# A change to a kernel

A Trainium2 kernel in raw Bass. Each change is traced through the code before it is run; then its result is given, and at the end why.

## The inputs

From the reference program:

~~~python
D_MODEL = 1024
BATCH = 1
SEQ = 256
DEPTH = 2
GRID_W = 64
CTX_LEN = 256
N_EVEN = (DEPTH + 1) // 2
N_ODD = DEPTH // 2
D_FF = 4 * D_MODEL
NORM_EPS = 1e-6
NEG_INF = -1e30
FNET_GROUPS = 8
FNET_GROUP_W = 64
FNET_W = FNET_GROUPS * FNET_GROUP_W
SSD_HEAD_DIM = 64
SSD_HEADS = 24
SSD_GROUPS = 4
SSD_HPG = SSD_HEADS // SSD_GROUPS
SSD_STATE = 128
SSD_INNER = SSD_HEADS * SSD_HEAD_DIM
SSD_CONV_DIM = SSD_INNER + 2 * SSD_GROUPS * SSD_STATE
SSD_CONV_W = 5
SSD_CHUNK = 128
EVEN_IN = FNET_W + SSD_INNER + SSD_CONV_DIM + 2 * SSD_HEADS
EVEN_MIX = FNET_W + SSD_INNER
HEAD_DIM = 64
WIN_Q_HEADS = 8
WIN_KV_HEADS = 2
WIN_GQA = WIN_Q_HEADS // WIN_KV_HEADS
WIN_RADIUS = 128
WIN_BLOCK = 128
NA_HEADS = 8
NA_ROWS = 8
NA_COLS = 16
ODD_IN = (WIN_Q_HEADS + 2 * WIN_KV_HEADS) * HEAD_DIM + 3 * NA_HEADS * HEAD_DIM
ODD_MIX = (WIN_Q_HEADS + NA_HEADS) * HEAD_DIM
ROPE_THETA = 10000.0
kernel_name = "hybrid_fourier_ssd_window_na_prefix_trunk"
~~~

The reference program's inputs, by name, type and shape:

~~~text
x: float32 [1, 256, 1024]
c: float32 [1, 1024]
ctx: float32 [1, 256, 1024]
c_ctx: float32 [1024]
w_mod: float32 [2, 1024, 6144]
b_mod: float32 [2, 6144]
norm_mix_g: float32 [2, 1024]
norm_ff_g: float32 [2, 1024]
w_ff1: float32 [2, 1024, 4096]
w_ff2: float32 [2, 4096, 1024]
w_in_even: float32 [1, 1024, 4656]
conv_w: float32 [1, 5, 2560]
conv_b: float32 [1, 2560]
dt_bias: float32 [1, 2, 24]
a_log: float32 [1, 2, 24]
d_skip: float32 [1, 24]
ssd_norm_g: float32 [1, 1536]
w_out_even: float32 [1, 2048, 1024]
w_in_odd: float32 [1, 1024, 2304]
q_norm_win: float32 [1, 64]
k_norm_win: float32 [1, 64]
sink_win: float32 [1, 8]
q_norm_na: float32 [1, 64]
k_norm_na: float32 [1, 64]
rpb_na: float32 [1, 8, 15, 31]
w_out_odd: float32 [1, 1024, 1024]
~~~

## The kernel

This version passes the check below. Parts that the changes do not touch are left out, as marked.

~~~python
import math
from contextlib import ExitStack
import concourse.bass as bass
from concourse import mybir
import numpy as np
ALU = mybir.AluOpType
ACT = mybir.ActivationFunctionType
AX = mybir.AxisListType.X
F32 = mybir.dt.float32
F32R = mybir.dt.float32r
P = 128
D = 1024
SEQ = 256
CTX = 256
T = SEQ + CTX
NCH = T // P
KT = D // P
NMOD = 6 * KT
D_FF = 4 * D
EPS = 1e-6
NEG = -1e30
GRID_W = 64
FN_W = 512
FN_T = FN_W // P
G = 4
R = 6
HD = 64
GX = R * HD
XT = GX // P
NS = 128
NH = G * R
INNER = NH * HD
COL_Z = FN_W
COL_X = COL_Z + INNER
COL_B = COL_X + INNER
COL_C = COL_B + G * NS
COL_DT = COL_C + G * NS
CONV_T = (INNER + 2 * G * NS) // P
CONV_W = 5
PADW = SEQ + CONV_W - 1
RING = 4
AHEAD = 2
LEAD = 3
FF_CHUNKS = D_FF // D
QUADS = 4
# ... lines 46 to 52 left out
MOD_AFTER = (0, 2, 4, 6, 8, 10, 11, 12)
MOD_ROW, MOD_COL, MOD_ADD = 13, 14, 15
B_GEMM = (0, 1)
B_TR = 2
B_AUX = (3, 7)
B_SEG = 4
B_Y = 6
SCAN_F = (2, 3, 0, 1)
SCAN_B = (3, 2, 1, 0)
STATES = [("f", 2), ("b", 3), ("f", 3), ("b", 2), ("f", 0), ("b", 1)]
NQ = 16
NKH = 10
ODD = ([("qn", i, 768 + P * i, SEQ) for i in range(4)] + [("kn", i, 1280 + P * i, T) for i in range(4)]
# ... lines 66 to 115 left out
ATTN = [(t, par, qt) for t in range(8) for par in range(2) for qt in range(2)]
N_VEC = 16
C0_W = 6 * P + 2 * P + 4 * SEQ + 2 * QUADS
C1_W = 2 * SEQ + 4 * P + 2 * P + SEQ + P
def script():
    s = [("vecs",)]
    pending, due = [], []
    def unit_done():
        for d in due:
            d[0] -= 1
        while due and due[0][0] <= 0:
            s.append(due.pop(0)[1])
    def mods(g, k):
        s.append(("mu", g, k))
        unit_done()
        if k == KT - 1:
            due.extend([[1, ("mrow", g)], [2, ("mcol", g)]])
    for k in range(KT):
        mods(0, k)
        if k >= 2:
            s.append(("xin", k - 2))
    s += [("xin", KT - 2), ("mrow", 0), ("xin", KT - 1), ("mcol", 0), ("prime",)]
    due.clear()
    s.append(("norm", 0, "mix"))
    def gemm(kind, i):
        for t in pending:
            s.append(("silu" if ("taps", t) in s else "taps", t))
        s.append(("gemm", kind, i))
        pending[:] = [t for t in pending if ("silu", t) not in s]
        unit_done()
        if kind == "conv":
            pending.append(i)
    rest = [(g, k) for g in range(1, MG0) for k in range(KT)]
    dft = {2: [("dtraw",)], 3: [("dtcol",)], 4: [("dtcum",)], 6: [("dftw", 0)], 7: [("dfts", 0), ("dftw", 1)], 8: [("dfts", 1), ("dftw", 2)]}
    for n, (kind, t) in enumerate([("conv", t) for t in conv_tiles(0)] + [("fn", t) for t in range(FN_T)]):
        gemm(kind, t)
# ... lines 152 to 163 left out
        def some():
            if fill:
                if fill[-1] == ("outA", 0):
                    s.append(("mixsplit", 0))
                gemm(*fill.pop())
# ... lines 169 to 219 left out
                    s.append(("osplit", i // 4))
    for m in range(KT):
        gemm("outO", m)
    s += [("norm", 1, "ff"), ("mlp", 1), ("out",)]
    return s
def mlp_plan(layer):
    g = [("ff1", m) for m in range(KT)] + [("ff2", m) for m in range(KT)]
    plan = []
    for n, q in enumerate(g):
        plan.append(q)
        if layer == 0 and n in MOD_AFTER:
            plan.append(("mod", MOD_AFTER.index(n)))
    return plan
def conv_tiles(g):
    return [12 + g, 16 + g] + [XT * g + i for i in range(XT)]
def trunk(nc, x, c, ctx, c_ctx, w_mod, b_mod, norm_mix_g, norm_ff_g, w_ff1, w_ff2, w_in_even, w_dt, conv_w,
          conv_b, dt_bias, a_log, d_skip, ssd_norm_g, w_out_even, w_in_odd, q_norm_win, k_norm_win,
          sink_win, q_norm_na, k_norm_na, rpb_na, w_out_odd, consts0, consts1, out):
    steps = script()
    def tile_of(w, t):
        return w[bass.ds(t, 1)].rearrange("t p k n -> (t p) k n")
    def mod_rows(layer, k, col, width):
        return w_mod[layer][P * k:P * k + P, bass.ds(col, width)]
    def source(kind, i):
        if kind == "fn":
            return tile_of(w_in_even, i)
        if kind == "z":
            return tile_of(w_in_even, COL_Z // P + i)
        if kind == "conv":
            return tile_of(w_in_even, COL_X // P + i)
        if kind in ("outA", "outB"):
            return tile_of(w_out_even, KT * (kind == "outB") + i)
        if kind == "outO":
            return tile_of(w_out_odd, i)
        return tile_of(w_in_odd, {o[:2]: o[2] for o in ODD}[(kind, i)] // P)
    unit, jobs, filled_by, freed_by, free_before = {}, {}, {}, {}, {}
    n_gemm = n_aux = n_sq = n_var = n_h = n_mix = 0
    seen = {}
    in_full = {b: 0 for b in range(8)}
    in_free = {b: 0 for b in range(8)}
    last = {}
    consumed = []
    def job(key, bank, freed=None, filled=None, n=1):
        if not filled:
            in_full[bank] += n
        if not freed:
            in_free[bank] += n
        jobs[key] = (bank, in_full[bank] - n + 1)
        filled_by[key] = filled or (f"full{bank}", jobs[key][1])
        freed_by[key] = freed or (f"free{bank}", in_free[bank])
        free_before[key] = last.get(bank)
        last[bank] = freed_by[key]
    for st in steps:
        k = st[0]
        nk = seen[k] = seen.get(k, 0) + 1
        if k == "mu":
            if st[2] == 0:
                job(("mrow", st[1]), (B_AUX[1], B_SEG)[st[1] % 2], filled=("mu_used", KT * (st[1] + 1)), freed=("row_done", st[1] + 1))
        elif k == "mcol":
            job(st, B_TR, filled=("mcol_done", st[1] + 1), freed=("modc_done", st[1] + 1))
        elif k == "gemm":
            unit[st] = len(consumed)
            kind = {"fn": "uf_done", "conv": "pad_done", "z": "gate_done", "v": "vT_done"}.get(st[1])
            if kind:
                nk = seen[kind] = seen.get(kind, 0) + 1
            elif st[1][:3] == "out":
                kind, nk = "h_done", n_h + 1
                n_h += 1
            else:
                kind, nk = "sq_done", n_sq + 1
                n_sq += 1
            b = B_GEMM[n_gemm % 2]
            job(st, b, freed=(kind, nk))
            consumed.append(filled_by[st])
            n_gemm += 1
        elif k == "mlp":
            unit[st] = len(consumed)
            assert n_gemm % 2 == 0
            n_h += FF_CHUNKS * KT
            for i, b in enumerate(B_GEMM):
                job(st + (b,), b, freed=("h_done", n_h - 1 + i), n=FF_CHUNKS * KT)
            if st[1] == 0:
                job(st + ("mrow",), B_AUX[1], filled=("mu_used", (MG0 + MG1) * KT), freed=("row_done", MG0 + MG1))
                job(st + ("mcol",), B_TR, filled=("mcol_done", MG0 + MG1), freed=("modc_done", MG0 + MG1))
            consumed += [None] * (FF_CHUNKS * 2 * KT - 4) + [(f"full{b}", in_full[b] - i) for i in (1, 0) for b in B_GEMM]
        elif k == "vecs":
            for q in range(4):
                job(st + (q,), B_TR, freed=("vt_done", 4) if q == 3 else None)
        elif k == "xin":
            n_h += 1
            job(st, (B_TR, B_Y)[st[1] % 2], freed=("h_done", n_h))
        elif k == "norm":
            n_sq += 1
            n_var += 1
            job(st, B_AUX[0], freed=("var_done", n_var))
        elif k == "dtraw":
            job(st, B_AUX[0], freed=("dtrow_done", 1))
        elif k == "dtcol":
            job(st, B_AUX[0], freed=("dtv_done", 1))
        elif k == "dtcum":
            job(st, B_AUX[0], freed=("dtx_done", 2))
            job(st + ("tot",), B_AUX[0], freed=("dtx_done", 3))
        elif k == "dftw":
            for q in range(2):
                job(st + (q,), B_AUX[0], freed=("vf_done", 2 * st[1] + q + 1))
        elif k == "dfts":
            n_mix += 1
            job(st, B_TR, freed=("mix_done", n_mix))
        elif k == "toks":
            job(st, (B_TR, B_Y)[nk % 2], freed=("xdt_done", nk))
        elif k == "yt":
            job(st, B_TR)
        elif k == "ynorm":
            n_mix += XT
        elif k == "vtok":
            job(st, B_TR, freed=("vtok_done", nk))
        elif k in ("state", "cb", "ysum", "hstat"):
            n_var += k in ("ysum", "hstat")
            job(st, B_AUX[n_aux % 2], freed={"state": ("ent_done", nk), "ysum": ("var_done", n_var),
                                             "hstat": ("var_done", n_var)}.get(k))
            n_aux += 1
        elif k == "seg":
            job(st, B_SEG, freed=("seg_done", nk))
        elif k == "y":
            job(st + ("d",), B_Y, freed=("y_done", nk))
            for q, none in (("f", SCAN_F[0]), ("b", SCAN_B[0])):
                if st[2] != none:
                    job(st + (q,), B_AUX[n_aux % 2])
                    n_aux += 1
        elif k == "rot":
            job(st, B_Y)
        elif k == "dup":
            job(st + (0,), B_TR, freed=("kd_done", 1))
            job(st + (1,), B_TR, freed=("kd_done", 2))
        elif k == "S":
            job(st, B_GEMM[st[1] % 2])
        elif k == "PT":
            job(st, B_AUX[0] if st[1] % 2 else B_SEG, freed=("pT_done", st[1] + 1))
        elif k == "O" and st[1] % 4 == 0:
            t = st[1] // 4
            job(("Opair", t), (B_Y, B_AUX[1])[t % 2], freed=("split_done", 5 * KT + t + 1), filled=("pv_done", 4 * t + 4))
        elif k == "out":
            for q in range(4):
                job(st + (q,), (B_TR, B_Y)[q % 2], freed=(("finv_done", "fin_done")[q % 2], q // 2 + 1))
    steps_of = lambda kind: [q for q in steps if q[0] == kind]
    gemms = steps_of("gemm")
    n_even = sum(g[1] in ("conv", "fn", "z", "outA", "outB") for g in gemms)
    loads = {("prime",): gemms[:LEAD], ("mlp", 0): gemms[n_even:n_even + LEAD]}
    for i, g in enumerate(gemms):
        loads[g] = gemms[i + LEAD:i + LEAD + 1] if (i < n_even) == (i + LEAD < n_even) else []
    with ExitStack() as stack:
        at = [16512]
        def place(name, shape, dt=F32, offset=None):
            size = 4 * int(np.prod(shape[1:]))
            if offset is None:
                offset = at[0]
                at[0] += (size + 31) // 32 * 32
            assert offset + size <= 229344, (name, offset, size)
            return nc.alloc_sbuf_tensor_at(name, shape, dt, offset=offset)
        hT = place("hT", [P, KT, T])
        a_hi = place("a_hi", [P, KT, T], F32R)
        a_lo = place("a_lo", [P, KT, T], F32R)
        raw_at = at[0]
        raw = place("raw", [P, RING, KT, P])
        w_hi = place("w_hi", [P, RING, KT, P], F32R)
        w_lo = place("w_lo", [P, RING, KT, P], F32R, offset=raw_at)
        c0 = place("c0", [P, C0_W])
        vt = place("vt", [P, 3, P])
        bc = place("bc", [P, P])
        mod = place("mod", [P, 2, NMOD, 2])
        coefA = place("coefA", [P, KT, 2])
        silc = place("silc", [P, KT, 2])
        sil32 = place("sil32", [P, KT, 32])
        mrow = place("mrow", [P, MI0 * P])
        dsk = place("dsk", [P, NH // 2])
        nega = place("nega", [P, 2 * NH])
        eps = place("eps", [P, 8])
        out_at = at[0]
        mixF = place("mixF", [P, 2 * KT, T])
        region = at[0]
        b_hi = place("b_hi", [P, KT, T], F32R)
        b_lo = place("b_lo", [P, KT, T], F32R)
        sq = place("sq", [P, 2, T])
        nt = place("nt", [P, 2, T])
        u32 = place("u32", [P, 2, T])
        hr = place("hr", [P, 2, T])
        hq = place("hq", [P, 2, T])
        top = at[0]
        vrow = place("vrow", [P, 3, P], offset=out_at)
        rowv = place("rowv", [1, P], offset=out_at + 1536)
        sct = place("sct", [P, KT, 2], offset=out_at + 2048)
        mring = place("mring", [P, MR0, QUADS * MI0 * P], offset=out_at + 8192)
        xload = place("xload", [P, NCH, D], offset=region)
        at[0] = region
        xbc = place("xbc", [P, 2, 5, T])
        gate = place("gate", [P, XT, T])
        btok = place("btok", [P, NCH, NS])
        xdt = place("xdt", [P, 2, NCH, GX])
        xw = place("xw", [P, 2, GX])
        hent_at = at[0]
        hent = place("hent", [P, 2, NCH - 1, GX])
        ey = place("ey", [P, 2, R, P])
        rr = place("rr", [P, R, P])
        cbm = place("cbm", [P, 2, P])
        ycomb = place("ycomb", [P, 2, GX])
        cpad = place("cpad", [P, 2, 2, PADW])
        cacc = place("cacc", [P, 2, T])
        cth = place("cth", [P, T])
        dts = {n: place("dt_" + n, [P, NCH, 2 * NH]) for n in ("dt", "dta", "ea", "dte", "tot")}
        zt = place("zt", [P, T])
        o = hent_at
        wdt = place("wdt", [P, KT, 2 * NH], offset=o)
        wdt_hi = place("wdt_hi", [P, KT, 2 * NH], F32R, offset=o + 1536)
        wdt_lo = place("wdt_lo", [P, KT, 2 * NH], F32R, offset=o + 3072)
        dtrow = place("dtrow", [2 * NH, T], offset=o + 6912)
        dts["tmp"] = place("dt_tmp", [P, NCH, 2 * NH], offset=o + 4608)
        dts["t2"] = place("dt_t2", [P, NCH, 2 * NH], offset=o + 5376)
        dts["t3"] = place("dt_t3", [P, NCH, 2 * NH], offset=o + 6144)
        o = region + 2 * 5 * T * 4 + XT * T * 4 + NCH * NS * 4
        uf = place("uf", [P, 2, T], offset=o)
        vf = place("vf", [P, NCH, 2 * P], offset=o + 4096)
        at[0] = out_at
        c1 = place("c1", [P, C1_W])
        qT = place("qT", [P, 8, SEQ])
        kT = place("kT", [P, 5, T])
        kdup = place("kdup", [P, 2, T])
        vtok = place("vtok", [P, NCH, 5 * P])
        at[0] = max(at[0], region + 2 * 16384)
        at[0] = max(at[0], top)
        vT = place("vT", [P, T])
        rp = place("rp", [P, 2, SEQ])
        sm = place("sm", [P, 8, 2])
        bias = place("bias", [P, 2, 8, SEQ], offset=region + 16384)
        prob = place("prob", [P, 2, T], offset=region + 32768 + 4096)
        pT = place("pT", [P, 2, T], offset=region + 32768 + 8192)
        fin = place("fin", [P, 2, D], offset=out_at)
        ident, tle, tge, tgt, tlt, ones = (c0[:, P * i:P * i + P] for i in range(6))
        pick = c0[:, C0_W - 2 * QUADS:C0_W]
        dftw = c0[:, 6 * P:8 * P]
        dfts = c0[:, 8 * P:8 * P + 4 * SEQ].rearrange("p (k c l) -> p k c l", k=2, c=2)
        cw = 0
        cuts = {}
        for name, w in (("cos", SEQ), ("sin", SEQ), ("perm", P), ("dup0", P), ("dup1", P), ("heads", P),
                        ("win", 2 * P), ("nam", SEQ), ("flip", P)):
            cuts[name] = c1[:, cw:cw + w]
            cw += w
        bmod1 = vt[:, 0, NMOD:2 * NMOD]
        bmodT = vt[:, 0, 0:2 * NMOD].rearrange("p (l f) -> p l f", l=2)
        gmixT = vt[:, 0, 96:112].rearrange("p (l f) -> p l f", l=2)
        gffT = vt[:, 0, 112:128].rearrange("p (l f) -> p l f", l=2)
        convwT = vt[:, 1, 0:100].rearrange("p (k t) -> p k t", k=CONV_W)
        convbT = vt[:, 1, 100:120]
        gssdT = vt[:, 2, 0:12]
        g_q = {"qw": 28, "kw": 29, "qn": 30, "kn": 31}
        ps = stack.enter_context(nc.psum_tensor("ps", [P, 8, 512], F32))
        sem = lambda n: stack.enter_context(nc.semaphore(n))
        bank_full = [sem(f"bank_full{b}") for b in range(8)]
        bank_free = [sem(f"bank_free{b}") for b in range(8)]
        raw_in = [sem(f"raw_in{i}") for i in range(RING)]
        mod_in = [sem(f"mod_in{i}") for i in range(MR0)]
        names = ("dtrow_done acc_sq tmp_sq mu_used row_done mcol_done modc_done sil_done hi_done lo_done c0_in c1_in vec_in wdt_in bias_in dve_seq act_seq consts_set vt_done "
                 "silc_done th0_done h_done sq_done var_done rstd_done nt_done u_done split_done coef_done "
                 "wdthi_done wdtlo_done dtv_done dte_done dtln_done dt_done dtx_done uf_done vf_done pad_done acc_done "
                 "th_done xbc_done xdt_done xw_done ent_done rr_done seg_done g_done y_done zt_done gate_done gated "
                 "ysq_done mix_done mixhi_done hr_done hq_done hidhi_done hid_done qraw_done qn_done rope_done "
                 "vT_done vtok_done kd_done bias_done max_done exp_done rs_done prob_done pT_done pv_done ohi_done "
                 "fin_done finv_done out_in").split()
        S = {n: sem(n) for n in names}
        (dtrow_done, acc_sq, tmp_sq, mu_used, row_done, mcol_done, modc_done, sil_done, hi_done, lo_done, c0_in, c1_in, vec_in, wdt_in, bias_in, dve_seq, act_seq,
         consts_set, vt_done, silc_done, th0_done, h_done, sq_done, var_done, rstd_done, nt_done,
         u_done, split_done, coef_done, wdthi_done, wdtlo_done, dtv_done, dte_done, dtln_done, dt_done, dtx_done,
         uf_done, vf_done, pad_done, acc_done, th_done, xbc_done, xdt_done, xw_done, ent_done, rr_done, seg_done,
         g_done, y_done, zt_done, gate_done, gated, ysq_done, mix_done, mixhi_done, hr_done, hq_done, hidhi_done,
         hid_done, qraw_done, qn_done, rope_done, vT_done, vtok_done, kd_done, bias_done, max_done,
         exp_done, rs_done, prob_done, pT_done, pv_done, ohi_done, fin_done, finv_done, out_in) = (S[n] for n in names)
        x_in = [sem(f"x_in{t}") for t in range(NCH)]
        def signalled(what):
            return S[what] if what in S else (bank_full if what[:4] == "full" else bank_free)[int(what[-1])]
        def filled(key):
            what, n = filled_by[key]
            return signalled(what), n
        def emptied(key):
            what, n = free_before[key]
            return signalled(what), n
        def filling(key):
            return bank_full[jobs[key][0]]
        def ledger():
            counts, last_result = {}, []
            def signal(s_):
                counts[s_] = counts.get(s_, 0) + 1
                last_result[:] = [s_, counts[s_]]
                return s_
            def freeing(key):
                what, n = freed_by[key]
                last_result[:] = [signalled(what), n]
                return signalled(what)
            def latest():
                return tuple(last_result)
            return signal, freeing, latest, counts
        odd_tokens = {o[:2]: o[3] for o in ODD}
        def tokens(st):
            return odd_tokens.get(st[1:], SEQ if st[1] == "outO" else T)
        norms = steps_of("norm")
        norm_n = {st: i for i, st in enumerate(norms)}
        h_before = {("norm", 0, "mix"): KT, ("norm", 0, "ff"): 3 * KT,
                    ("norm", 1, "mix"): (3 + FF_CHUNKS) * KT, ("norm", 1, "ff"): (4 + FF_CHUNKS) * KT}
        mlp_h = {0: 3 * KT, 1: (4 + FF_CHUNKS) * KT}
        count = lambda kind, which=None: {q: i for i, q in enumerate([q for q in steps if q[0] == kind and (which is None or q[1] in which)])}
        conv_n, z_n = count("gemm", ("conv",)), count("gemm", ("z",))
        tok_n, seg_n, st_n, y_n = count("toks"), count("seg"), count("state"), count("y")
        seg_l, st_l = steps_of("seg"), steps_of("state")
        qk_n = {q[1:]: i for q, i in count("gemm", ("qn", "kn", "qw", "kw")).items()}
        hn_n, rot_n = count("hnorm"), count("rot")
        cb_n, hstats = count("cb"), steps_of("hstat")
        dirs = {"f": 0, "b": 1}
        scans = {"f": SCAN_F, "b": SCAN_B}
        rms_n = {q: i + 1 for i, q in enumerate([q for q in steps if q[0] in ("norm", "ysum", "hstat")])}
        split_at = {("norm", 0, "mix"): 0, ("mixsplit", 0): KT, ("mixsplit", 1): 2 * KT,
                    ("norm", 0, "ff"): 3 * KT, ("norm", 1, "mix"): 4 * KT, "attn": 5 * KT, ("norm", 1, "ff"): 6 * KT}
        starts = {gemms[0]: 0, ("gemm", "outA", 0): KT, ("gemm", "outB", 0): 2 * KT,
                  ("gemm", ODD[0][0], ODD[0][1]): 4 * KT, ("gemm", "outO", 0): 5 * KT}
        reader = {("mixsplit", 0): ("gemm", "z", G * XT - 1), ("norm", 0, "ff"): ("gemm", "outA", KT - 1),
                  ("norm", 1, "mix"): ("mlp", 0), "attn": ("gemm", "v", 4), ("norm", 1, "ff"): ("gemm", "outO", KT - 1)}
        def readers(st):
            r = reader.get(st)
            if r and r[0] == "mlp":
                return [(bank_full[b], jobs[r + (b,)][1] - 1 + FF_CHUNKS * KT) for b in B_GEMM]
            return [filled(r)] if r else []
        def entering(d, ch):
            i = scans[d].index(ch) - 1
            return None if i < 0 else i
        def y_jobs(g, ch):
            return [("y", g, ch, q) for q in "dfb" if ("y", g, ch, q) in jobs]
        def rms_of(st):
            if st[0] == "norm":
                return sq[:, 0, 0:SEQ] if st == ("norm", 1, "ff") else sq[:, 0, :]
            if st[0] == "ysum":
                return gate[:, 0, :]
            return nt[:, qk_n[st[1:]] % 2, 0:odd_tokens[st[1:]]]
        def ktile(kind, i):
            if kind[0] == "q":
                return qT[:, i + 4 * (kind == "qn"), :]
            return kT[:, i + (kind == "kn"), :]
        def slot_free(u):
            what, n = consumed[u - RING]
            return signalled(what), n
        def loop_slot_free(st, n):
            k, back = (n - RING, 0) if n >= RING else (n - RING + 2 * KT, 1)
            b, first = jobs[st + (B_GEMM[k % 2],)]
            return bank_full[b], first + k // 2 - back * KT, KT
        heads = lambda ap: ap.rearrange("p (r d) -> p r d", r=R)
        block = stack.enter_context(nc.Block())
        @block.sync
        def _(sp):
            vec = [(vrow[0:96, 0, :], b_mod.rearrange("l (f p) -> (l f) p", p=P)),
                   (vrow[96:112, 0, :], norm_mix_g.rearrange("l (f p) -> (l f) p", p=P)),
                   (vrow[112:128, 0, :], norm_ff_g.rearrange("l (f p) -> (l f) p", p=P)),
                   (vrow[0:100, 1, :], conv_w[0].rearrange("k (t p) -> (k t) p", p=P)),
                   (vrow[100:120, 1, :], conv_b[0].rearrange("(t p) -> t p", p=P)),
                   (vrow[0:12, 2, :], ssd_norm_g[0].rearrange("(t p) -> t p", p=P)),
                   (vrow[12:20, 2, :], c.rearrange("b (t p) -> (b t) p", p=P)),
                   (vrow[20:28, 2, :], c_ctx.rearrange("(t p) -> t p", p=P)),
                   (rowv[:, 0:48], a_log.rearrange("a b c -> a (b c)")),
                   (rowv[:, 48:96], dt_bias.rearrange("a b c -> a (b c)")),
                   (rowv[:, 96:120], d_skip), (rowv[:, 120:128], sink_win)]
            for n, g in enumerate((q_norm_win, k_norm_win, q_norm_na, k_norm_na)):
                vec.append((vrow[28 + n:29 + n, 2, :].rearrange("o (i d) -> o i d", i=2), g.unsqueeze(1).broadcast_to([1, 2, HD])))
            assert len(vec) == N_VEC
            sp.dma_start(c0[:, :], consts0).then_inc(c0_in, 16)
            for dst, src in vec:
                sp.dma_start(dst, src).then_inc(vec_in, 16)
            def load(u, src):
                if u >= RING:
                    sp.wait_ge(*slot_free(u))
                sp.dma_start(raw[:, u % RING, :, :], src).then_inc(raw_in[u % RING], 16)
            for st in steps:
                if st[0] == "mu":
                    _, g, kk = st
                    n = KT * g + kk
                    if n >= MR0:
                        sp.wait_ge(mu_used, n - MR0 + 1)
                    sp.dma_start(mring[:, n % MR0, :], mod_rows(0, kk, QUADS * MI0 * P * g, QUADS * MI0 * P)).then_inc(mod_in[n % MR0], 16)
                elif st == ("xin", 0):
                    for t in range(NCH):
                        src = (x, ctx)[t // 2][0, P * (t % 2):P * (t % 2) + P, :]
                        sp.dma_start(xload[:, t, :], src).then_inc(x_in[t], 16)
                elif st[0] == "dtraw":
                    sp.dma_start(wdt[:, :, :], w_dt)\
                        .then_inc(wdt_in, 16)
                elif st[0] in ("prime", "gemm"):
                    for g in loads[st]:
                        load(unit[g], source(g[1], g[2]))
                    if st[0] == "gemm" and st[1] in ("qn", "kn"):
                        for last_read in readers(("norm", 1, "mix")):
                            sp.wait_ge(*last_read)
                        at_ = qk_n[st[1:]]
                        for r, kr in ((at_ // 2, 2 * (at_ % 2)), (at_ // 2, 2 * (at_ % 2) + 1)):
                            src = bass.AP(tensor=rpb_na.tensor, offset=rpb_na.offset + (kr - r + 7) * 31 + 15 - 63,
                                          ap=[[1, 64], [465, 8], [1, 64]])
                            dst = bias[64 * (r % 2):64 * (r % 2) + 64, r // 2, :, 64 * kr:64 * kr + 64]
                            sp.dma_start(dst, src).then_inc(bias_in, 16)
                elif st == ("norm", 0, "ff"):
                    sp.wait_ge(split_done, split_at[("mixsplit", 1)] + KT)
                    sp.dma_start(c1[:, :], consts1).then_inc(c1_in, 16)
                elif st[0] == "mlp":
                    L = st[1]
                    u0, plan = unit[st], mlp_plan(L)
                    with sp.Fori(0, FF_CHUNKS, 1) as cc:
                        n = 0
                        for kind, m in plan:
                            if kind == "mod":
                                sp.wait_ge(mu_used, MU0 + m - MR1 + 1 + cc * KT)
                                sp.dma_start(mring[:, m % MR1, 0:QUADS * MI1 * P],
                                             mod_rows(1, m, cc * (QUADS * MI1 * P), QUADS * MI1 * P)).then_inc(mod_in[m % MR1], 16)
                                continue
                            s_, first, step = loop_slot_free(st, n)
                            sp.wait_ge(s_, first + cc * step)
                            slot = (u0 + n) % RING
                            src = tile_of((w_ff1, w_ff2)[kind == "ff2"], cc * KT + (FF_CHUNKS * KT * L + m))
                            sp.dma_start(raw[:, slot, :, :], src).then_inc(raw_in[slot], 16)
                            n += 1
                    for g in loads.get(st, []):
                        load(unit[g], source(g[1], g[2]))
            sp.wait_ge(fin_done, 2)
            sp.wait_ge(finv_done, 2)
            sp.dma_start(out[0].rearrange("(t p) d -> p t d", p=P), fin[:, :, :]).then_inc(out_in, 16)
            sp.wait_ge(out_in, 16)
        @block.gpsimd
        def _(pool):
            pool.memset(eps[:, :], EPS).then_inc(consts_set, 1)
            pool.memset(cpad[:, :, :, :], 0.0).then_inc(consts_set, 1)
            pool.memset(sil32[:, :, :], 0.0).then_inc(consts_set, 1)
            n_acc = n_tmp = 0
            for st in steps:
                if st[0] == "norm":
                    ntok = SEQ if st == ("norm", 1, "ff") else T
                    acc, tmp = sq[:, 0, 0:ntok], nt[:, 0, 0:ntok]
                    for f in range(KT - 1):
                        hs = hT[:, f, 0:ntok]
                        pool.wait_ge(h_done, h_before[st] - KT + f + 1)
                        if f:
                            pool.wait_ge(acc_sq, n_acc)
                            pool.tensor_tensor(tmp, hs, hs, ALU.mult).then_inc(tmp_sq, 1)
                            n_tmp += 1
                            pool.wait_ge(tmp_sq, n_tmp)
                            pool.tensor_tensor(acc, acc, tmp, ALU.add).then_inc(acc_sq, 1)
                        else:
                            pool.tensor_tensor(acc, hs, hs, ALU.mult).then_inc(acc_sq, 1)
                        n_acc += 1
                elif st == ("dup",):
                    pool.wait_ge(bias_in, 16 * 16)
                    pool.wait_ge(c1_in, 16)
                    for qt in range(2):
                        pool.tensor_tensor(bias[:, qt, :, :], bias[:, qt, :, :], cuts["nam"][:, None, :].broadcast_to([P, 8, SEQ]),
                                           ALU.add).then_inc(bias_done, 1)
                elif st[0] == "state":
                    _, g, d, ch = st
                    n, di = st_n[st], dirs[d]
                    pool.wait_ge(xdt_done, tok_n[("toks", g, SCAN_F[-1])] + 1)
                    pool.wait_ge(dtx_done, 3)
                    if n >= 2:
                        pool.wait_ge(*filled(st_l[n - 2]))
                    pool.tensor_tensor(heads(xw[:, n % 2, :]), heads(xdt[:, di, ch, :]),
                                       dts["dte"][:, ch, NH * di + R * g:NH * di + R * g + R].unsqueeze(2).broadcast_to([P, R, HD]),
                                       ALU.mult).then_inc(xw_done, 1)
                elif st[0] == "seg":
                    _, g, d, ch = st
                    n, di = seg_n[st], dirs[d]
                    if n == 0:
                        pool.wait_ge(dt_done, 1)
                        pool.wait_ge(c0_in, 16)
                    else:
                        pool.wait_ge(*filled(seg_l[n - 1]))
                    pool.tensor_tensor(rr[:, :, :],
                                       dts["dta"][:, ch, NH * di + R * g:NH * di + R * g + R].unsqueeze(2).broadcast_to([P, R, P]),
                                       (tle, tge)[di][:, None, :].broadcast_to([P, R, P]), ALU.mult).then_inc(rr_done, 1)
        @block.scalar
        def _(act):
            signal, freeing, latest, counts = ledger()
            def high(u, passes=0):
                act.wait_ge(raw_in[u % RING], 16 * (u // RING + 1) + passes)
                nc.scalar.activation(w_hi[:, u % RING, :, :], raw[:, u % RING, :, :], ACT.Copy).then_inc(hi_done, 1)
            for st in steps:
                k = st[0]
                if k == "vecs":
                    act.wait_ge(vt_done, 3)
                    nc.scalar.activation(sct[:, :, :], vt[:, 2, 12:28].rearrange("p (s t) -> p t s", s=2), ACT.Tanh,
                                             scale=0.5).then_inc(signal(th0_done), 1)
                    act.wait_ge(vt_done, 4)
                    nc.scalar.activation(nega[:, :], bc[:, 0:48], ACT.Exp).then_inc(signal(th0_done), 1)
                elif k == "norm":
                    ntok = SEQ if st == ("norm", 1, "ff") else T
                    act.wait_ge(h_done, h_before[st])
                    nc.scalar.activation(sq[:, 1, 0:ntok], hT[:, KT - 1, 0:ntok], ACT.Square).then_inc(signal(sq_done), 1)
                    b = jobs[st][0]
                    act.wait_ge(consts_set, 2)
                    act.wait_ge(*filled(st))
                    nc.scalar.activation(rms_of(st), ps[:, b, 0:ntok], ACT.Sqrt, scale=1.0 / D, bias=eps[:, 0:1]).then_inc(signal(var_done), 1)
                    act.wait_ge(coef_done, norm_n[st] + 1)
                    for last_read in readers(st):
                        act.wait_ge(*last_read)
                    for f in range(KT):
                        n = KT * norm_n[st] + f
                        act.wait_ge(nt_done, n + 1)
                        if n >= 2:
                            act.wait_ge(split_done, split_at[st] + f - 1 if f >= 2 else split_at[norms[norm_n[st] - 1]] + KT - 1 + f)
                        sh = f + (0 if st[2] == "mix" else 3 * KT)
                        for i in range(ntok // SEQ):
                            nc.scalar.activation(u32[:, f % 2, SEQ * i:SEQ * i + SEQ], nt[:, f % 2, SEQ * i:SEQ * i + SEQ],
                                                     ACT.Identity, bias=mod[:, st[1], sh, i:i + 1], scale=coefA[:, f, i:i + 1]).then_inc(signal(act_seq), 1)
                        act.wait_ge(*latest())
                        nc.scalar.activation(a_hi[:, f, 0:ntok], u32[:, f % 2, 0:ntok], ACT.Copy).then_inc(signal(u_done), 1)
                elif k == "dtraw":
                    act.wait_ge(wdt_in, 16)
                    nc.scalar.activation(wdt_hi[:, :, :], wdt[:, :, :], ACT.Copy).then_inc(signal(wdthi_done), 1)
                elif k == "dtcol":
                    act.wait_ge(dtv_done, 1)
                    nc.scalar.activation(dts["t2"][:, :, :], dts["tmp"][:, :, :], ACT.Abs).then_inc(signal(act_seq), 1)
                    act.wait_ge(*latest())
                    nc.scalar.activation(dts["t3"][:, :, :], dts["t2"][:, :, :], ACT.Exp, scale=-1.0).then_inc(signal(dte_done), 1)
                    act.wait_ge(*latest())
                    nc.scalar.activation(dts["ea"][:, :, :], dts["t3"][:, :, :], ACT.Ln, bias=1.0).then_inc(signal(dtln_done), 1)
                elif k == "dtcum":
                    b = jobs[st][0]
                    act.wait_ge(*filled(st))
                    nc.scalar.activation(dts["ea"][:, :, :], ps[:, b, 0:192].rearrange("p (c h) -> p c h", c=NCH), ACT.Exp).then_inc(signal(dtx_done), 1)
                    nc.scalar.activation(dts["dte"][:, :, :], ps[:, b, 192:384].rearrange("p (c h) -> p c h", c=NCH), ACT.Exp).then_inc(signal(dtx_done), 1)
                    b = jobs[st + ("tot",)][0]
                    act.wait_ge(*filled(st + ("tot",)))
                    nc.scalar.activation(dts["tot"][:, :, :], ps[:, b, 0:192].rearrange("p (c h) -> p c h", c=NCH), ACT.Exp).then_inc(signal(dtx_done), 1)
                elif k == "prime":
                    for u in range(AHEAD):
                        high(u)
                elif k == "mrow":
                    j = st[1]
                    if j >= 1:
                        act.wait_ge(mcol_done, j)
                    b = jobs[st][0]
                    act.wait_ge(*filled(st))
                    nc.scalar.activation(mrow[:, :], ps[:, b, :], ACT.Copy).then_inc(signal(row_done), 1)
                elif k == "gemm":
                    high(unit[st] + AHEAD)
                    b, _ = jobs[st]
                    if st[1] == "conv":
                        n = conv_n[st]
                        if n == 0:
                            act.wait_ge(consts_set, 2)
                        if n >= 2:
                            act.wait_ge(acc_done, n - 1)
                        act.wait_ge(*filled(st))
                        nc.scalar.activation(cpad[:, n % 2, :, 2:2 + SEQ], ps[:, b, :].rearrange("p (s t) -> p s t", s=2), ACT.Copy).then_inc(signal(pad_done), 1)
                    elif st[1] == "z":
                        n = z_n[st]
                        act.wait_ge(*filled(st))
                        if n >= 1:
                            act.wait_ge(gate_done, n)
                        nc.scalar.activation(zt[:, :], ps[:, b, :], ACT.Tanh, scale=0.5).then_inc(signal(zt_done), 1)
                    elif st[1] in ("qn", "kn", "qw", "kw"):
                        ntok = tokens(st)
                        act.wait_ge(*filled(st))
                        nc.scalar.activation(ktile(*st[1:]), ps[:, b, 0:ntok], ACT.Copy).then_inc(signal(qraw_done), 1)
                        n_sq = qk_n[st[1:]]
                        if n_sq >= 2:
                            act.wait_ge(*filled(hstats[n_sq - 2]))
                        nc.scalar.activation(sq[:, n_sq % 2, 0:ntok], ps[:, b, 0:ntok], ACT.Square).then_inc(signal(sq_done), 1)
                    elif st[1] == "v":
                        act.wait_ge(*filled(st))
                        if st[2] >= 1:
                            act.wait_ge(*filled(("vtok", st[2] - 1)))
                        nc.scalar.activation(vT[:, :], ps[:, b, :], ACT.Copy).then_inc(signal(vT_done), 1)
                elif k == "silu":
                    n = conv_n[("gemm", "conv", st[1])]
                    act.wait_ge(acc_done, n + 1)
                    if n >= 1:
                        act.wait_ge(xbc_done, n)
                    nc.scalar.activation(cth[:, :], cacc[:, n % 2, :], ACT.Tanh).then_inc(signal(th_done), 1)
                elif k == "vtok":
                    b = jobs[st][0]
# ... lines 798 to 833 left out
                elif k == "mlp":
                    L = st[1]
# ... lines 836 to 899 left out
        def _(dve):
            v = nc.vector
            signal, freeing, latest, counts = ledger()
            def low(u, passes=0):
                dve.wait_ge(hi_done, u + 1 + passes)
                v.tensor_tensor(w_lo[:, u % RING, :, :], raw[:, u % RING, :, :], w_hi[:, u % RING, :, :].bitcast(F32),
                                ALU.subtract).then_inc(lo_done, 1)
            def residual(st, key, m, L, gate_tile):
                b = jobs[key][0]
                dve.wait_ge(*filled(key))
                halves = tokens(st) // SEQ
                for i in range(halves):
                    hs = hT[:, m, SEQ * i:SEQ * i + SEQ]
                    v.scalar_tensor_tensor(out=hs, in0=ps[:, b, SEQ * i:SEQ * i + SEQ],
                                               scalar=mod[:, L, gate_tile, i:i + 1], in1=hs, op0=ALU.mult, op1=ALU.add).then_inc(signal(h_done if i == halves - 1 else dve_seq), 1)
            v.memset(coefA[:, 0, 0:1], 0.0).then_inc(signal(hid_done), 1)
            v.memset(coefA[:, 0, 1:2], 0.0).then_inc(signal(hid_done), 1)
            for st in steps:
                k = st[0]
                if k == "vecs":
# ... lines 920 to 949 left out
                    v.tensor_copy(sil32[:, :, 0:2], silc[:, :, :]).then_inc(signal(sil_done), 1)
                elif k == "prime":
                    for u in range(AHEAD):
                        low(u)
# ... lines 954 to 966 left out
                elif k == "norm":
                    L = st[1]
# ... lines 969 to 980 left out
                    def scaled(f):
                        n = KT * norm_n[st] + f
                        if n >= 2:
                            dve.wait_ge(u_done, n - 1)
                        ins = v.tensor_tensor(nt[:, f % 2, 0:ntok], hT[:, f, 0:ntok], rms, ALU.mult).then_inc(signal(nt_done), 1)
                    scaled(0)
                    scaled(1)
                    for f in range(KT):
                        dve.wait_ge(u_done, KT * norm_n[st] + f + 1)
                        v.tensor_tensor(a_lo[:, f, 0:ntok], u32[:, f % 2, 0:ntok], a_hi[:, f, 0:ntok].bitcast(F32), ALU.subtract).then_inc(signal(split_done), 1)
                        if f + 2 < KT:
                            scaled(f + 2)
                elif k == "dtraw":
                    dve.wait_ge(wdthi_done, 1)
                    v.tensor_tensor(wdt_lo[:, :, :], wdt[:, :, :], wdt_hi[:, :, :].bitcast(F32), ALU.subtract).then_inc(signal(wdtlo_done), 1)
                    b = jobs[st][0]
                    dve.wait_ge(*filled(st))
# ... lines 998 to 1169 left out
                elif k == "mlp":
                    L = st[1]
# ... lines 1172 to 1272 left out
        def _(pe):
            mm = nc.tensor.matmul
            def product(out_ap, n, hi, lo, ntok, ready=None):
                for k in range(KT):
                    if ready:
                        pe.wait_ge(ready[0], ready[1] + k)
                    for j, (w_, x_) in enumerate(((w_hi, hi), (w_hi, lo), (w_lo, hi))):
                        ins = mm(out_ap, w_[:, n % RING, k, :], x_[:, k, 0:ntok], start=(k == 0 and j == 0), stop=(k == KT - 1 and j == 2))
                return ins
            def row_product(b, slot, kk, width):
                for q in range(QUADS):
                    ins = mm(ps[32 * q:32 * q + 32, b, 0:width], sil32[:, kk, :], mring[:, slot, width * q:width * q + width],
                             start=(kk == 0), stop=(kk == KT - 1), skip_group_check=True)
                return ins
            def columns(b, n):
                for i in range(n):
                    ins = mm(ps[:, b, 2 * QUADS * i:2 * QUADS * i + 2 * QUADS], mrow[:, P * i:P * i + P], pick, start=True, stop=True)
                return ins
            n_sq = 0
            for st in steps:
# ... lines 1293 to 1333 left out
                elif k == "norm":
# ... lines 1335 to 1342 left out
                    mm(ps[:, b, 0:ntok], ones, sq[:, 1, 0:ntok], start=False, stop=True).then_inc(filling(st), 1)
                elif k == "dtraw":
                    pe.wait_ge(wdtlo_done, 1)
                    pe.wait_ge(split_done, KT)
# ... lines 1347 to 1474 left out
                elif k == "mlp":
                    L = st[1]
# ... lines 1477 to 1594 left out
_INS = ["x", "c", "ctx", "c_ctx", "w_mod", "b_mod", "norm_mix_g", "norm_ff_g", "w_ff1", "w_ff2", "w_in_even", "w_dt", "conv_w",
        "conv_b", "dt_bias", "a_log", "d_skip", "ssd_norm_g", "w_out_even", "w_in_odd", "q_norm_win", "k_norm_win",
        "sink_win", "q_norm_na", "k_norm_na", "rpb_na", "w_out_odd"]
def tiled(w):
    a = np.asarray(w)
    a = a.reshape(-1, a.shape[-2] // D, KT, P, a.shape[-1] // P, P)
    return a.transpose(0, 1, 4, 3, 2, 5).reshape(-1, P, KT, P)
def laid_out(inputs):
    arrays = {name: np.asarray(inputs[name]) for name in _INS if name != "w_dt"}
    w_in = arrays["w_in_even"][0]
    arrays["w_dt"] = w_in[:, COL_DT:].reshape(KT, P, 2 * NH).transpose(1, 0, 2)
    arrays["w_in_even"] = tiled(w_in[:, :COL_DT])
    for name in ("w_ff1", "w_ff2", "w_out_even", "w_in_odd", "w_out_odd"):
        arrays[name] = tiled(arrays[name])
    return {name: np.ascontiguousarray(arrays[name]) for name in _INS}
def kernel(**inputs):
# ... lines 1611 to 1618 left out
    for name, a in arrays.items():
        maps[f"in_{name}"] = a
        args.append(nc.dram_tensor(f"in_{name}", a.shape, _mybir.dt.from_np(a.dtype), kind="ExternalInput").ap())
    args.append(nc.dram_tensor("out_0", (1, SEQ, D), _mybir.dt.float32, kind="ExternalOutput").ap())
# ... lines 1623 to 1626 left out
~~~

## The check

Each version is built for the chip and then run in the instruction-level simulator with its race detector on. The run must end, and the outputs must be finite and agree with the reference within bounds. A version can fail by a data race, a semaphore race, a deadlock, NaN or inf, wrong values, a read of memory that it has not written, or a refusal by the build. The simulator fills memory that was never written with NaN and refuses most reads of bytes that still belong to an earlier tile.

## Change 1, to the kernel above

~~~diff
--- before.py
+++ after.py
@@ -402,6 +402,7 @@
         sq = place("sq", [P, 2, T])
         nt = place("nt", [P, 2, T])
         u32 = place("u32", [P, 2, T])
+        hr_at = at[0]
         hr = place("hr", [P, 2, T])
         hq = place("hq", [P, 2, T])
         top = at[0]
@@ -416,7 +417,6 @@
         btok = place("btok", [P, NCH, NS])
         xdt = place("xdt", [P, 2, NCH, GX])
         xw = place("xw", [P, 2, GX])
-        hent_at = at[0]
         hent = place("hent", [P, 2, NCH - 1, GX])
         ey = place("ey", [P, 2, R, P])
         rr = place("rr", [P, R, P])
@@ -427,7 +427,7 @@
         cth = place("cth", [P, T])
         dts = {n: place("dt_" + n, [P, NCH, 2 * NH]) for n in ("dt", "dta", "ea", "dte", "tot")}
         zt = place("zt", [P, T])
-        o = hent_at
+        o = hr_at
         wdt = place("wdt", [P, KT, 2 * NH], offset=o)
         wdt_hi = place("wdt_hi", [P, KT, 2 * NH], F32R, offset=o + 1536)
         wdt_lo = place("wdt_lo", [P, KT, 2 * NH], F32R, offset=o + 3072)
@@ -603,12 +603,12 @@
                     for t in range(NCH):
                         src = (x, ctx)[t // 2][0, P * (t % 2):P * (t % 2) + P, :]
                         sp.dma_start(xload[:, t, :], src).then_inc(x_in[t], 16)
-                elif st[0] == "dtraw":
-                    sp.dma_start(wdt[:, :, :], w_dt)\
-                        .then_inc(wdt_in, 16)
                 elif st[0] in ("prime", "gemm"):
                     for g in loads[st]:
                         load(unit[g], source(g[1], g[2]))
+                    if st[0] == "prime":
+                        sp.dma_start(wdt[:, :, :], w_dt)\
+                            .then_inc(wdt_in, 16)
                     if st[0] == "gemm" and st[1] in ("qn", "kn"):
                         for last_read in readers(("norm", 1, "mix")):
                             sp.wait_ge(*last_read)
~~~

### Trace

1. Hunks in order.
 - `hr_at = at[0]` is recorded just before `hr` is placed. It adds a name and moves no buffer.
 - `hent_at = at[0]` is deleted. `hent` itself stays where it was.
 - `o = hr_at` replaces `o = hent_at`. This moves `wdt`, `wdt_hi`, `wdt_lo`, `dt_tmp`, `dt_t2`, `dt_t3` and `dtrow`.
 - On the sync queue, the `wdt` DMA (`wdt_in`, 16) moves from step `dtraw` to `prime`, after the three weight loads.

2. Offsets from `region`. The first layout is b_hi 0, b_lo 16384, sq 32768, nt 36864, u32 40960, hr 45056, hq 49152, top 53248. So `hr_at` is region+45056.
 The second layout is xbc 0 (20480 bytes), gate 20480 (6144), btok 26624 (2048), xdt 28672 (12288), xw 40960 (3072), hent 44032 (9216), ey 53248 (6144).
 The old base was region+44032, so the shift is 1024 bytes.

3. New extents:
 - wdt 45056–46592
 - wdt_hi to 48128
 - wdt_lo to 49664
 - tmp to 50432
 - t2 to 51200
 - t3 to 51968
 - dtrow, [48, 512], 51968–54016

 All offsets are multiples of 32. `at[0]` is not touched, so no total grows. `hent_at` has no other printed use, and `hr_at` is bound before it is used.

4. Can the early DMA write bytes that something earlier still uses? The DMA now runs with no wait ahead of it at `prime`, and the three loads have u = 0, 1, 2 < RING, so none of them waits either. It may therefore land during the xin transposes and the first norm.
 `xload` is region+0–16384, far below. `mring` starts at out_at+8192, which is region−24576, with 8192 bytes per slot if MI0 is 4 (the `mrow` copy of a whole 512-wide bank fits that). MR0 is left out, but reaching 45056 would take nine slots, and then the ring would run through `xload` too.
 The norm uses sq, nt and u32. u32 ends exactly at 45056: slot 1 is 43008–45056. The old wdt at 44032 lay on the last 1024 bytes of that slot, which the norm writes with `u32[:, f % 2, ...]`; the new base clears it. That closes the overlap for f = 1, 3, 5, 7.

5. Does `hr` or `hq` hold anything at that time? Their semaphores `hr_done` and `hq_done` belong with the hidden-layer ones. The bodies of `mlp` are left out, but no printed line of the norm names hr or hq. mlp 0 comes after the even-layer gemms, so hr is first needed long after wdt is dead. No conflict shows.

6. Who reads wdt, and is it complete? ScalarE does `act.wait_ge(wdt_in, 16)` before the `wdt_hi` copy. VectorE waits `wdthi_done` 1 and PE waits `wdtlo_done` 1. There is one DMA with +16, and the Trainium skill's DMA page says that the full 16 means all data landed. `prime` occurs once in the script, so `wdt_in` never mixes two DMAs. No read precedes the write.

7. Does dropping the `dtraw` branch disturb the queue? At `dtraw` the sync loop now matches no branch and goes on. The moved DMA waits on nothing, so it cannot block later loads; for example, the load for u = 4 still waits on `slot_free(4)`. No cycle arises.

8. New overlap: dtrow's last 768 bytes (53248–54016) are now ey's first 768, where formerly dtrow ended at 52992 inside hent. Can ey be written while dtrow is live?
 The dtrow reader in dtcol is partly left out. Its bank feeds `dtv_done`, ScalarE waits `dtv_done` 1 and produces `dtln_done`, and the names lead on to `dt_done`. The ey writer sits in unseen lines; it consumes seg results. The first seg is gated by `pool.wait_ge(dt_done, 1)` before `rr`, then rr_done, PE and the bank. Thus the first ey write follows dtrow's last use through semaphores. Nothing printed reads dtrow later.

9. hent against the moved temporaries: 45056–53248 lies within hent. The first hent write needs a state product; `xw` waits `dtx_done` 3, which follows dtcum, dt and hence the reads of tmp and t3. wdt_hi and wdt_lo are read by dtraw matmuls that precede `dtrow_done`. The same chain orders these.

10. xw (40960–44032), uf (28672–32768) and vf (32768–36864) do not meet the new range. cpad at 66560 is clear of it, so the Pool memset does not touch it.

11. Weighing. The riskiest access is the unguarded early write to wdt during the first norm; u32 ending at 45056 closes it. Next is dtrow in ey, which is closed by `pool.wait_ge(dt_done, 1)`. Unseen bodies of dtcol and seg leave a small doubt. The forecast is a pass.

Verdict before the run: it passes the check (chance of passing: 91 in 100).

### Result

The version passed the check. It also gave the right result on a Trainium2 chip.

## Why change 1 passed

A near version failed with a data race:

~~~text
RaceCondition: Single-core race (core 0)
WRITE(u32_71) without proper synchronization with prior op WRITE(wdt_98) that updates wdt_in to 16, but this WRITE only waited on wdt_in >= 0. The prior op is SDMA packets on HWDGE queue of SP (qSPDynamicHW) engines 0,1,2,3,4,5,6,7,8,9,10,11,12,13,14,15 (#32 on engine 0).
Prior Instruction I-159 :  SP DMACopy out=[dt.float32@wdt_98_set:[[384, 128], [1, 384]]] in=[dt.float32@in_w_dt_set:[[384, 128], [1, 384]]] queue=qSPDynamicHW mode=Copy oob_is_err=True cce_op=AluOpType.bypass single_packet=False ant_dge_precooked=True  update:S[wdt_in]+=16
[cut]
~~~

From that version to this one:

~~~diff
--- before.py
+++ after.py
@@ -403,4 +403,5 @@
         nt = place("nt", [P, 2, T])
         u32 = place("u32", [P, 2, T])
+        hr_at = at[0]
         hr = place("hr", [P, 2, T])
         hq = place("hq", [P, 2, T])
@@ -417,5 +418,4 @@
         xdt = place("xdt", [P, 2, NCH, GX])
         xw = place("xw", [P, 2, GX])
-        hent_at = at[0]
         hent = place("hent", [P, 2, NCH - 1, GX])
         ey = place("ey", [P, 2, R, P])
@@ -428,5 +428,5 @@
         dts = {n: place("dt_" + n, [P, NCH, 2 * NH]) for n in ("dt", "dta", "ea", "dte", "tot")}
         zt = place("zt", [P, T])
-        o = hent_at
+        o = hr_at
         wdt = place("wdt", [P, KT, 2 * NH], offset=o)
         wdt_hi = place("wdt_hi", [P, KT, 2 * NH], F32R, offset=o + 1536)
~~~

Moving the `wdt` load to `prime` removes its protection by position. In the original kernel, sync had already passed gemm loads that wait on `slot_free(u)`; for u = 4 that is the bank result of gemm 0, whose inputs are the first norm's splits. At `prime` the three loads have u = 0, 1, 2, below `RING`, so none of them waits; the only waits the sync queue has passed by then are those on `mu_used` in the `mu` steps, which do not order the DMA after the first norm, so it may land during that norm.

The address therefore decides. `u32` spans region+40960 to 45056. With `o = hent_at`, `wdt` would start at region+44032 and share 1024 bytes with the second `u32` slot, which ScalarE writes for f = 1, 3, 5, 7. The near version has that base, and its message names this pair: `WRITE(u32_71)` against `WRITE(wdt_98)`, with the writer having waited only on `wdt_in >= 0`.

`hr_at = at[0]`, taken after `u32` is placed, with `o = hr_at`, starts `wdt` at 45056, exactly where `u32` ends. It now lies over `hr`, which no printed line of the first norm touches.

The deciding rule comes from the code's addresses and the message: a DMA's write and another engine's write to shared bytes need an ordering wait. `act.wait_ge(wdt_in, 16)` orders the reader of `wdt`, not the first norm's `u32` writes, which come before it.

The trace in hindsight. Step 4 decided it: no wait ahead of the DMA orders it after the first norm, and `u32` ends at 45056 where `wdt` begins. Its words "no wait ahead of it" hold for step `prime` itself; the earlier `mu` steps can wait on `mu_used`, which does not change the conclusion. The recount gives the same offsets, extents and 1024-byte shift. Steps 5, 8 and 9 rested partly on left-out lines, among them the `mlp` bodies, the readers of `dtrow`, the writer of `ey`, and the writer of `hent`. The passing run reports no race on the 768 bytes of `dtrow` that now fall in `ey`, nor on `hr`, which settles those doubts for the simulator. The right result on the chip agrees.

To carry over. When a DMA into overlaid memory is issued earlier, list the waits it used to stand behind, then compute in bytes which buffers are still read or written in the new interval and check that its destination clears them.
